# Final normalisation split over three engines, with retimed norm hand-offs, mean matmuls and S5 input stores

A Trainium2 kernel in raw Bass, reviewed for correctness before it was run.

## The reference

~~~python
import math
import jax, jax.numpy as jnp
from jax import lax
import numpy as np
D_MODEL = 2048
BATCH = 1
SEQ = 256
DEPTH = 2
N_MIXERS = 2
N_ATTN_LAYERS = (DEPTH + 1) // 2
N_SSM_LAYERS = DEPTH // 2
N_HEADS = 16
HEAD_DIM = D_MODEL // N_HEADS
DILATED_GROUPS = ((128, 1), (512, 4), (2048, 16))
N_DGROUPS = len(DILATED_GROUPS)
ATTN_BLOCK = 128
QK_COLS = N_DGROUPS * N_HEADS * HEAD_DIM
V_COLS = N_HEADS * HEAD_DIM
ATTN_IN_COLS = 2 * QK_COLS + V_COLS
SSM_GROUP = 16
SSM_NGROUPS = D_MODEL // SSM_GROUP
SSM_STATE = 64
STEP_MIN = 0.001
STEP_MAX = 0.1
D_FF = 5632
CONV_W = 3
EPS = 1e-6
kernel_name = "hybrid_dilated_attn_s5_convffn_adaln"
def rms_norm(x, g):
    xf = x.astype(jnp.float32)
    y = xf * lax.rsqrt(jnp.mean(xf * xf, axis=-1, keepdims=True) + EPS)
    return (y * g.astype(jnp.float32)).astype(x.dtype)
def alibi_slopes():
    return 2.0 ** (-8.0 * jnp.arange(1, N_HEADS + 1, dtype=jnp.float32) / N_HEADS)
def dilated_branch(q, k, v, window, dilation):
    B, T, H, dh = q.shape
    blk = ATTN_BLOCK
    span = window // dilation
    L = -(-T // dilation)
    nb = -(-L // blk)
    Lp = nb * blk
    Tp = Lp * dilation
    def to_classes(a):
        a = jnp.pad(a, ((0, 0), (0, Tp - T), (0, 0), (0, 0)))
        a = a.reshape(B, Lp, dilation, H, dh).transpose(0, 2, 1, 3, 4)
        return a.reshape(B, dilation, nb, blk, H, dh)
    def with_prev(a):
        prev = jnp.pad(a, ((0, 0), (0, 0), (1, 0), (0, 0), (0, 0), (0, 0)))[:, :, :-1]
        return jnp.concatenate([prev, a], axis=3)
    qb = to_classes(q)
    kk = with_prev(to_classes(k))
    vv = with_prev(to_classes(v))
    s = jnp.einsum('brnqhc,brnkhc->brnhqk', qb, kk,
                   preferred_element_type=jnp.float32) * (HEAD_DIM ** -0.5)
    qi = jnp.arange(blk)[:, None]
    kj = jnp.arange(2 * blk)[None, :]
    dist = blk + qi - kj
    nidx = jnp.arange(nb)[:, None, None]
    valid = (dist >= 0) & (dist <= span) & (nidx * blk + kj - blk >= 0)
    bias = -alibi_slopes()[:, None, None] * (dist * dilation).astype(jnp.float32)
    s = jnp.where(valid[:, None], s + bias, -jnp.inf)
    m = jnp.max(s, axis=-1, keepdims=True)
    e = jnp.exp(s - m)
    den = jnp.sum(e, axis=-1, keepdims=True)
    lse = (m + jnp.log(den))[..., 0]
    p = e / den
    o = jnp.einsum('brnhqk,brnkhc->brnqhc', p, vv.astype(jnp.float32))
    o = o.reshape(B, dilation, Lp, H, dh).transpose(0, 2, 1, 3, 4).reshape(B, Tp, H, dh)[:, :T]
    lse = lse.transpose(0, 1, 2, 4, 3).reshape(B, dilation, Lp, H).transpose(0, 2, 1, 3)
    lse = lse.reshape(B, Tp, H)[:, :T]
    return o, lse
def dilated_attention(h, w_in, w_out):
    B, T, _ = h.shape
    proj = h @ w_in
    q, k, v = jnp.split(proj, [QK_COLS, 2 * QK_COLS], axis=-1)
    q = q.reshape(B, T, N_DGROUPS, N_HEADS, HEAD_DIM)
    k = k.reshape(B, T, N_DGROUPS, N_HEADS, HEAD_DIM)
    v = v.reshape(B, T, N_HEADS, HEAD_DIM)
    outs, lses = [], []
    for g, (window, dilation) in enumerate(DILATED_GROUPS):
        o, l = dilated_branch(q[:, :, g], k[:, :, g], v, window, dilation)
        outs.append(o)
        lses.append(l)
    wts = jax.nn.softmax(jnp.stack(lses, axis=0), axis=0)
    o = sum(wts[g][..., None] * outs[g] for g in range(N_DGROUPS))
    return o.reshape(B, T, V_COLS).astype(h.dtype) @ w_out
def _ssm_combine(left, right):
    a1r, a1i, b1r, b1i = left
    a2r, a2i, b2r, b2i = right
    return (a2r * a1r - a2i * a1i,
            a2r * a1i + a2i * a1r,
            a2r * b1r - a2i * b1i + b2r,
            a2r * b1i + a2i * b1r + b2i)
def _s5_core(ug, lb_re, lb_im, bb_re, bb_im, c_re, c_im):
    T = ug.shape[0]
    bu_re = jnp.einsum('tgc,gpc->tgp', ug, bb_re)
    bu_im = jnp.einsum('tgc,gpc->tgp', ug, bb_im)
    ar = jnp.broadcast_to(lb_re, (T,) + lb_re.shape)
    ai = jnp.broadcast_to(lb_im, (T,) + lb_im.shape)
    _, _, xr, xi = lax.associative_scan(_ssm_combine, (ar, ai, bu_re, bu_im), axis=0)
    return jnp.einsum('tgp,gcp->tgc', xr, c_re) - jnp.einsum('tgp,gcp->tgc', xi, c_im)
def s5_mixer(h, w_in, log_step, a_re, a_im, b_re, b_im, c_re, c_im, d_skip, w_gate, w_out):
    B, T, _ = h.shape
    f32 = jnp.float32
    u = (h @ w_in).astype(f32)
    ug = u.reshape(B, T, SSM_NGROUPS, SSM_GROUP)
    step = jnp.exp(log_step.astype(f32))[:, None]
    lr, li = a_re.astype(f32), a_im.astype(f32)
    mag = jnp.exp(lr * step)
    ang = li * step
    lb_re = mag * jnp.cos(ang)
    lb_im = mag * jnp.sin(ang)
    nr, ni = lb_re - 1.0, lb_im
    den = lr * lr + li * li
    coef_re = ((nr * lr + ni * li) / den)[..., None]
    coef_im = ((ni * lr - nr * li) / den)[..., None]
    br, bi = b_re.astype(f32), b_im.astype(f32)
    bb_re = coef_re * br - coef_im * bi
    bb_im = coef_re * bi + coef_im * br
    cr, ci = c_re.astype(f32), c_im.astype(f32)
    y = lax.map(lambda us: _s5_core(us, lb_re, lb_im, bb_re, bb_im, cr, ci), ug)
    y = y.reshape(B, T, D_MODEL) + d_skip.astype(f32) * u
    g = jax.nn.gelu(y).astype(h.dtype)
    g = g * jax.nn.sigmoid(g @ w_gate)
    return g @ w_out
def conv_ffn(h, w_up, conv_w, conv_b, w_down):
    T = h.shape[1]
    a = h @ w_up
    ap = jnp.pad(a, ((0, 0), (CONV_W - 1, 0), (0, 0)))
    a = conv_b + sum(conv_w[j] * ap[:, j:j + T] for j in range(CONV_W))
    gate, up = jnp.split(a, 2, axis=-1)
    return (jax.nn.silu(gate) * up) @ w_down
def setup_inputs(seed: int = 0) -> dict:
    key = jax.random.key(seed)
    ks = iter(jax.random.split(key, 32))
    f32 = jnp.float32
    def nrm(shape, std):
        return std * jax.random.normal(next(ks), shape, f32)
    D, F, G, P, C = D_MODEL, D_FF, SSM_NGROUPS, SSM_STATE, SSM_GROUP
    NA, NB = N_ATTN_LAYERS, N_SSM_LAYERS
    x = nrm((BATCH, SEQ, D), 1.0)
    c = nrm((BATCH, D), 1.0)
    ada_w = nrm((DEPTH, D, 6 * D), 0.3 * D ** -0.5)
    ada_b = nrm((DEPTH, 6 * D), 0.01)
    norm1_g = 1.0 + nrm((DEPTH, D), 0.05)
    norm2_g = 1.0 + nrm((DEPTH, D), 0.05)
    attn_w_in = nrm((NA, D, ATTN_IN_COLS), D ** -0.5)
    attn_w_out = nrm((NA, V_COLS, D), V_COLS ** -0.5)
    ssm_w_in = nrm((NB, D, D), D ** -0.5)
    ssm_log_step = jax.random.uniform(next(ks), (NB, G), f32,
                                      minval=math.log(STEP_MIN), maxval=math.log(STEP_MAX))
    ssm_a_re = -0.5 * jnp.exp(nrm((NB, G, P), 0.05))
    ssm_a_im = jnp.pi * jnp.arange(P, dtype=f32) + nrm((NB, G, P), 0.01)
    ssm_b_re = nrm((NB, G, P, C), (2.0 * C) ** -0.5)
    ssm_b_im = nrm((NB, G, P, C), (2.0 * C) ** -0.5)
    ssm_c_re = nrm((NB, G, C, P), P ** -0.5)
    ssm_c_im = nrm((NB, G, C, P), P ** -0.5)
    ssm_d = nrm((NB, D), 0.5)
    ssm_w_gate = nrm((NB, D, D), D ** -0.5)
    ssm_w_out = nrm((NB, D, D), D ** -0.5)
    ffn_w_up = nrm((DEPTH, D, 2 * F), D ** -0.5)
    ffn_conv_w = nrm((DEPTH, CONV_W, 2 * F), CONV_W ** -0.5)
    ffn_conv_b = nrm((DEPTH, 2 * F), 0.01)
    ffn_w_down = nrm((DEPTH, F, D), F ** -0.5)
    final_norm_g = 1.0 + nrm((D,), 0.05)
    return {"x": x, "c": c, "ada_w": ada_w, "ada_b": ada_b,
            "norm1_g": norm1_g, "norm2_g": norm2_g,
            "attn_w_in": attn_w_in, "attn_w_out": attn_w_out,
            "ssm_w_in": ssm_w_in, "ssm_log_step": ssm_log_step,
            "ssm_a_re": ssm_a_re, "ssm_a_im": ssm_a_im,
            "ssm_b_re": ssm_b_re, "ssm_b_im": ssm_b_im,
            "ssm_c_re": ssm_c_re, "ssm_c_im": ssm_c_im,
            "ssm_d": ssm_d, "ssm_w_gate": ssm_w_gate, "ssm_w_out": ssm_w_out,
            "ffn_w_up": ffn_w_up, "ffn_conv_w": ffn_conv_w, "ffn_conv_b": ffn_conv_b,
            "ffn_w_down": ffn_w_down, "final_norm_g": final_norm_g}
def reference(x, c, ada_w, ada_b, norm1_g, norm2_g, attn_w_in, attn_w_out,
              ssm_w_in, ssm_log_step, ssm_a_re, ssm_a_im, ssm_b_re, ssm_b_im,
              ssm_c_re, ssm_c_im, ssm_d, ssm_w_gate, ssm_w_out,
              ffn_w_up, ffn_conv_w, ffn_conv_b, ffn_w_down, final_norm_g):
    cs = jax.nn.silu(c)
    for i in range(DEPTH):
        j = i // N_MIXERS
        mod = (cs @ ada_w[i] + ada_b[i])[:, None, :]
        sh1, sc1, g1, sh2, sc2, g2 = jnp.split(mod, 6, axis=-1)
        h = rms_norm(x, norm1_g[i]) * (1.0 + sc1) + sh1
        if i % N_MIXERS == 0:
            mix = dilated_attention(h, attn_w_in[j], attn_w_out[j])
        else:
            mix = s5_mixer(h, ssm_w_in[j], ssm_log_step[j], ssm_a_re[j], ssm_a_im[j],
                           ssm_b_re[j], ssm_b_im[j], ssm_c_re[j], ssm_c_im[j],
                           ssm_d[j], ssm_w_gate[j], ssm_w_out[j])
        x = x + g1 * mix
        h = rms_norm(x, norm2_g[i]) * (1.0 + sc2) + sh2
        x = x + g2 * conv_ffn(h, ffn_w_up[i], ffn_conv_w[i], ffn_conv_b[i], ffn_w_down[i])
    return rms_norm(x, final_norm_g)
_drawn_inputs = setup_inputs
def setup_inputs(seed=0):
    import zlib
    import numpy as np
    out = dict(_drawn_inputs(seed))
    spreads = {}
    factors = {'ada_b': 5.044,
     'norm1_g': 8.0,
     'norm2_g': 4.524,
     'ssm_log_step': 64.0,
     'ssm_a_re': 64.0,
     'ssm_a_im': 64.0,
     'ssm_b_re': 64.0,
     'ssm_b_im': 64.0,
     'ssm_c_re': 64.0,
     'ssm_c_im': 64.0,
     'ssm_w_gate': 8.0,
     'ffn_conv_b': 8.0}
    for name, (base, spread) in spreads.items():
        noise = np.random.default_rng([zlib.crc32(name.encode()), seed]).standard_normal(out[name].shape)
        drawn = base * np.exp(spread * noise) if base else spread * noise
        out[name] = __import__('jax').numpy.asarray(drawn.astype(out[name].dtype))
    for name, factor in factors.items():
        out[name] = (out[name] * factor).astype(out[name].dtype)
    return out
~~~

## The kernel before

This version passed the check below.

Parts that the change does not touch are left out, as marked.

~~~python
import functools
import math
from contextlib import ExitStack
import numpy as np
import concourse.bass as bass
from concourse import mybir
F32 = mybir.dt.float32
F32R = mybir.dt.float32r
I32 = mybir.dt.int32
ALU = mybir.AluOpType
ACT = mybir.ActivationFunctionType
AX = mybir.AxisListType
P = 128
D = 2048
T = 256
KT = D // P
HEADS = 16
GROUPS = ((128, 1), (512, 4), (2048, 16))
NG = len(GROUPS)
SCALE = P ** -0.5
F = 5632
FB = F // P
HALF = FB // 2
EPS = 1e-6
SG, SC, SP_ = 128, 16, 64
TILES = SG * SP_ // P
NEG = -1e30
PIECE = 8
HI_FIRST, LO_FIRST = 4, 4
LAG = 4
RAW = 8
S5_RAW = 4
MODW = 1024
FIRST_PARTS = (0, 2, 1, 3)
ROW_FROM = 5
EARLY, EARLY_STEPS = 9, 21
HELD = ("qkv0", "qkv1")
MODB = MODW // P
ADA = 4
WIDE = {"qkv", "ssm_out", "up1a", "up1a_end", "down1a", "up1b", "up1b_end",
        "down1b"}
CHUNK = 4
NCH = T // CHUNK
class Stream:
    def __init__(self, name, base, blocks_before, slots, uses, count, pieces, ring, tight, ada, sum_due, take_due,
                 crossed):
# ... lines 47 to 62 left out
    def number(self, i, j):
        return self.base + i * self.length + j
    def block(self, i, b):
        return self.block0 + i * self.blocks + b
    def landed(self, i, j):
# ... lines 68 to 149 left out
def build(nc, a, out):
    st = plan()
    ctx = ExitStack()
    with ctx:
        def sb(name, shape, dt=F32):
            return ctx.enter_context(nc.sbuf_tensor(name, [P, *shape], dt))
        def bank(name, shape):
            return ctx.enter_context(nc.psum_tensor(name, [P, *shape], F32))
        def sem(name):
            return ctx.enter_context(nc.semaphore(name))
        with nc.sbuf_tensor("before", [P, 2 * HALF * T + 2 * KT * T], F32) as before:
# ... lines 161 to 219 left out
        acc_spare = raw[:, RAW - 1, :]
        t16a, _ = cut(raw_flat, (RAW - 1) * MODW, TILES, SC)
        t16b, _ = cut(raw_flat, (RAW - 2) * MODW, TILES, SC)
        early = [cut(h_flat, (KT + 4 * n) * T, MODW)[0] for n in range(4)]
        early += [cut(a_flat, 0, MODW)[0]] + [ada[:, n, :] for n in range(ADA)]
        partial = [cut(work, o, T)[0] for o in (3584, 3840, 4096, 4352, 4608, 4864, 3072, 5120, 5376, 2048, 2304, 2560,
                                                2816, 5632)]
        partial += [cut(held[:, :], b * T, T)[0] for b in range(14)]
        hf, o = cut(work, 0, 8, T)
        normed, _ = cut(work, 0, KT, T)
        qk, o = cut(work, 0, 2, 6, T)
        v_t, o = cut(work, o, T)
        v_sb, o = cut(work, o, 2, P)
        rel, o = cut(work, o, NG, T)
        s0, o = cut(work, o, NG, P)
        s1, o = cut(work, o, NG, T)
        p_t, o = cut(work, o, 3 * P)
        taps, o = cut(work, 2048, FB, 2, 3)
        tap_b, o = cut(work, o, FB, 2)
# ... lines 239 to 296 left out
        cs_d = nc.dram_tensor("cs_d", [2 * MODW], F32, kind="Internal").ap()
        ef_d = nc.dram_tensor("ef_d", [KT, P, 256], F32, kind="Internal").ap()
        cw_d = nc.dram_tensor("cw_d", [KT, P, 4 * 2 * SC], F32, kind="Internal").ap()
        lam_d = nc.dram_tensor("lam_d", [2, KT, CHUNK * 512], F32, kind="Internal").ap()
        lamr_d = nc.dram_tensor("lamr_d", [KT, 2, SC, CHUNK * 512], F32, kind="Internal").ap()
        tab_d = nc.dram_tensor("tab_d", [KT, P, 512], F32, kind="Internal").ap()
        cp_d = nc.dram_tensor("cp_d", [KT, P, 640], F32, kind="Internal").ap()
        bp_d = nc.dram_tensor("bp_d", [KT, P, 512], F32, kind="Internal").ap()
        u_d = nc.dram_tensor("u_d", [KT, P * T], F32, kind="Internal").ap()
# ... lines 306 to 338 left out
            sem("conv0"), sem("conv1"), sem("silu_ready"), sem("gated_ready"), sem("act_hi"), sem("act_lo"))
        pair = lambda name: [sem(name + "0"), sem(name + "1")]
        ef_in_s, tab_out, cp_in_s, cp_out, lamb_in = (pair("ef_in_s"), pair("tab_out"), [sem(f"cp_in_s{n}") for n in range(3)], [sem(f"cp_out{n}") for n in range(3)],
                                                      pair("lamb_in"))
        tab_link, tab_made, cp_link, cp_made, bp_link, bp_made = (
            sem("tab_link"), sem("tab_made"), sem("cp_link"), sem("cp_made"), sem("bp_link"), sem("bp_made"))
        bp_out = pair("bp_out")
        tab_ld, cp_ld, bp_ld, bst_ld, u_ld = pair("tab_ld"), pair("cp_ld"), pair("bp_ld"), pair("bst_ld"), pair("u_ld")
        u_out, e_done, kb_done, kd_made, cw_clear, cw_made, mag_made = (
            sem("u_out"), sem("e_done"), sem("kb_done"), sem("kd_made"), sem("cw_clear"), sem("cw_made"), sem("mag_made"))
        turned_in, zin_made, scanned, turned_out, x_made, y_done = (
            sem("turned_in"), sem("zin_made"), sem("scanned"), sem("turned_out"), sem("x_made"), sem("y_done"))
        ypre_done, gelu_done, g_hi, g_lo = (
            sem("ypre_done"), sem("gelu_done"), sem("g_hi"), sem("g_lo"))
        conv2, tail_added = sem("conv2"), sem("tail_added")
        q_tail, up_tail = sem("q_tail"), sem("up_tail")
        gf_ready, gm_ready, gg_hi, gg_lo = (
            sem("gf_ready"), sem("gm_ready"), sem("gg_hi"), sem("gg_lo"))
        out_ready, out_done = sem("out_ready"), sem("out_done")
        UPS = {"up0a": 0, "up0a_end": 18, "up0b": 22, "up0b_end": 40,
               "up1a": 44, "up1a_end": 54, "up1b": 66, "up1b_end": 86}
        first_wide_pair = min([UPS[n] for n in UPS if n in WIDE])
        def tails_before(name):
            n = 0
            for s in st.values():
                if s.name == name:
                    return n
                if s.wide and not s.name.startswith(("up", "qkv")):
# ... lines 367 to 385 left out
        def _(sp):
# ... lines 387 to 410 left out
            def weights(name, src, done=0):
                s = st[name]
                def load(i, j):
# ... lines 414 to 422 left out
                    if s.ada:
                        part0 = s.ada[0]
                        for late_by, k in s.parts_at(i, j):
# ... lines 426 to 428 left out
                            if s.name == "gate" and k == 0:
                                sp.wait_ge(ypre_done, KT)
                            wait(sp, ada_used, KT * (part - 4) + k - ADA + 1)
                            source = a["ada_w"][4, k] if name == "qkv1" or late_by and name == "qkv" else (
                                a["ada_t"][i + part0 + late_by - ROW_FROM, k])
                            sp.dma_start(ada[:, k % ADA, :], source).then_inc(ada_in[k % ADA], 16)
                    if name == "qkv0":
                        for e in early_at(j):
# ... lines 437 to 449 left out
            weights("qkv0", lambda i, b: a["w_in"][b // 7, b % 7], done=2)
            weights("qkv1", lambda i, b: a["w_in"][b // 7, b % 7])
            weights("qkv", lambda i, b: a["w_in"][2 * i + 4 + b // 7, b % 7])
            weights("attn_out", lambda i, b: a["w_out"][b])
            ffn(0)
            weights("ssm_in", lambda i, b: a["ssm_w_in"][b])
            weights("gate", lambda i, b: a["ssm_w_gate"][b])
            weights("ssm_out", lambda i, b: a["ssm_w_out"][b])
            ffn(1)
            for q in range(4):
                sp.wait_ge(out_ready, 4 * q + 4)
                sp.dma_start(out[:, 4 * q:4 * q + 4, :], normed[:, 4 * q:4 * q + 4, :]).then_inc(out_done, 16)
            sp.wait_ge(out_done, 64)
        @block.scalar
        def _(act):
            act.dma_start(prep[:, 0:3, :], a["ssm_p"]).then_inc(prep_in, 16)
            act.dma_start(cs_first[0:1], a["c_row"]).then_inc(c_row_in, 16)
            act.wait_ge(c_in, 16)
            act.wait_ge(ones_ready, 1)
            nc.scalar.activation(cs[:], cs[:], ACT.Silu).then_inc(cs_ready, 1)
            act.wait_ge(c_row_in, 16)
            nc.scalar.activation(cs_first[0:1], cs_first[0:1], ACT.Silu).then_inc(row_made, 1)
# ... lines 472 to 476 left out
            act.wait_ge(row_made, 1)
            act.dma_start(cs_d.unsqueeze(0), cs_first[0:1]).then_inc(row_stored, 16)
            act.wait_ge(x_in, 16)
            for k in range(KT):
                nc.scalar.activation(squares[:, k, :], x[:, k, :], ACT.Square).then_inc(first_sq, 1)
            act.wait_ge(consts_in, 16 * 10)
            def high(s):
                def f(i, j):
# ... lines 485 to 487 left out
                    nc.scalar.activation(w_hi[:, j % LAG, 0:nk * P], raw[:, j % s.ring, 0:nk * P],
                                         ACT.Copy).then_inc(hi_ready, 1)
                return f
            def split_first(name, over):
# ... lines 492 to 624 left out
            def plain(name, carry=None, keep=False):
# ... lines 626 to 674 left out
                        return f
                    def store_bp(n):
                        def f(i):
                            act.wait_ge(bp_made, n + 1)
                            act.dma_start(bp_d[n], bp_o[:, n % 2].rearrange("p a b c -> p (a b c)")).then_inc(bp_out[n % 2], 16)
                        return f
                    for n in range(KT):
                        late.setdefault(3 * n, []).append(load_b(n))
                        late.setdefault(3 * n + 5, []).append(store_bp(n))
                return run_steps(act, s.count, s.length, high(s), late, carry=carry, keep=keep)
            def up(name, layer, carry):
                s = st[name]
                pair0 = UPS[name]
                f0 = pair0 - 44 * layer
                def tail(pl, side):
                    def f(i):
                        pair = pair0 + i * (s.blocks // 2) + pl
                        block_ready(s, i, 2 * pl + side)
                        wait(act, conv2, 2 * (pair - first_wide_pair) + side - 1)
                        nc.scalar.activation(whole[:, side, :], proj[side][:, T:2 * T], ACT.Copy).then_inc(up_tail, 1)
                    return f
                def tap2(pl, side):
                    def f(i):
                        pair = pair0 + i * (s.blocks // 2) + pl
                        fb = f0 + i * (s.blocks // 2) + pl
                        if s.wide:
                            act.wait_ge(block_out, s.block(i, 2 * pl + side) + 1)
                        else:
                            block_ready(s, i, 2 * pl + side)
                        wait(act, gated_ready, pair - 1)
                        nc.scalar.activation(conv[:, pl % 2, side, :], whole[:, side, :] if s.wide else proj[side][:, 0:T],
                                             ACT.Identity,
                                             bias=tap_b[:, fb, side:side + 1],
                                             scale=taps[:, fb, side, 2:3]).then_inc(conv0, 1)
                        if side == 1:
                            if s.wide:
                                act.wait_ge(conv2, 2 * (pair - first_wide_pair) + 1)
                            else:
                                act.wait_ge(block_out, s.block(i, 2 * pl) + 1)
# ... lines 714 to 752 left out
            def load_cp(n):
                wait(act, kb_done, n - 1)
                wait(act, cw_made, n - 1)
                act.dma_start(cp[:, n % 2].rearrange("p a b c -> p (a b c)"), cp_d[n]).then_inc(cp_ld[n % 2], 16)
                act.dma_start(bst[:, n % 2].rearrange("p a b c -> p (a b c)"), a["ssm_bs"][n]).then_inc(bst_ld[n % 2], 16)
            def load_bp(n):
                wait(act, e_done, n - 1)
                act.dma_start(bp[:, n % 2].rearrange("p a b c -> p (a b c)"), bp_d[n]).then_inc(bp_ld[n % 2], 16)
            split_first("ssm_in", ffn(0))
            for q in range(2):
                act.wait_ge(bp_out[q], 16 * KT // 2)
            act.wait_ge(mod_ready, 20)
            act.wait_ge(lo_ready, st["ssm_in"].base)
            load_bp(0)
            load_cp(0)
# ... lines 768 to 773 left out
            late = {}
            def take_u(n):
                def f(i):
                    block_ready(s5, i, n)
                    wait(act, ypre_done, n - 3)
                    nc.scalar.activation(u[:, n % 4], proj[n % 2][:, 0:T].rearrange("p (a j) -> p j a", j=CHUNK),
                                         ACT.Copy).then_inc(block_out, 1)
                    act.wait_ge(block_out, s5.block(i, n) + 1)
                    act.dma_start(u_d[n].rearrange("(p f) -> p f", p=P), u[:, n % 4].rearrange("p a b -> p (a b)")
                                  ).then_inc(u_out, 16)
                return f
            def turn_u(n):
                def f(i):
                    act.wait_ge(u_out, 16 * (n + 1))
                    wait(act, e_done, n - 1)
                    act.dma_start(u_rows[:, n % 2], u_d[n].rearrange("(q m a) -> m q a", q=4, a=NCH)).then_inc(u_ld[n % 2], 16)
                return f
            def widen_c(n):
                def f(i):
                    act.wait_ge(cp_ld[n % 2], 16 * (n // 2 + 1))
                    act.wait_ge(cw_clear, 1)
                    wait(act, y_done, n - 1)
                    for g in range(2):
                        rows = slice(g * SP_, (g + 1) * SP_)
                        ins = nc.scalar.activation(
                            c_wide[rows, n % 2, :, :, g * SC:(g + 1) * SC],
                            cp[rows, n % 2, :, 1:5, :].rearrange("p q k (r o) -> p q (k r) o", r=2), ACT.Copy)
                    ins.then_inc(cw_made, 1)
                return f
            def gelu(n):
                def f(i):
                    act.wait_ge(ypre_done, n + 1)
                    wait(act, g_lo, n - 1)
                    nc.scalar.activation(geluo[:, n % 2, :], ypre[:, n % 2, :], ACT.Gelu_apprx_tanh).then_inc(gelu_done, 1)
                    act.wait_ge(gelu_done, n + 1)
                    nc.scalar.activation(a_hi[:, n, :], geluo[:, n % 2, :], ACT.Copy).then_inc(g_hi, 1)
                return f
            def ahead(load, n):
                return lambda i: load(n)
            for n in range(KT):
                late.setdefault(2 * n + (4 if n == KT - 1 else 5), []).append(take_u(n))
                late.setdefault(2 * n + 6, []).append(turn_u(n))
                late.setdefault(2 * n + 9, []).append(widen_c(n))
                if n + 2 < KT:
                    late.setdefault(2 * n + 9, []).append(ahead(load_bp, n + 2))
                    late.setdefault(2 * n + 10, []).append(ahead(load_cp, n + 2))
                    late.setdefault(2 * n + 10, []).append(ahead(load_tab, n + 2))
                late.setdefault(2 * n + 13, []).append(gelu(n))
            carry = run_steps(act, s.count, s.length, high(s), late, done=HI_FIRST + 1, keep=True)
            s = st["gate"]
            late = {}
            def gate(b):
                def f(i):
                    n = i * s.blocks + b
                    block_ready(s, i, b)
                    wait(act, gm_ready, n - 1)
                    nc.scalar.activation(sig[:, b % 2, :], home(s, b), ACT.Sigmoid).then_inc(block_out, 1)
                return f
            def gate_high(b):
                def f(i):
                    n = i * s.blocks + b
                    act.wait_ge(gm_ready, n + 1)
                    nc.scalar.activation(h_hi[:, n, :], gmul[:, b % 2, :], ACT.Copy).then_inc(gg_hi, 1)
                return f
            for b in range(s.blocks):
                late.setdefault(s.end_of[b] + 4, []).append(gate(b))
                late.setdefault(s.end_of[b] + 6, []).append(gate_high(b))
            carry = run_steps(act, s.count, s.length, high(s), late, carry=moved(carry, {4: 3, 5: 3, 7: 4, 9: 5, 11: 5}),
                              keep=True)
            load_taps(1)
            split_first("up1a", plain("ssm_out", sooner(carry, 4), keep=True))
            norm(3, 1, 3 * KT, following="up1a")
            ffn(1)
        @block.vector
        def _(dve):
            V = nc.vector
            links = [0]
            def link(ins):
                links[0] += 1
                ins.then_inc(prep_link, 1)
                dve.wait_ge(prep_link, links[0])
            def exp_small(dst, src, k, r, q):
                magic = 12582912.0
# ... lines 857 to 897 left out
            def inverse_root(number):
                dve.wait_ge(mean_ready, number + 1)
                V.tensor_scalar(meansq, mean_ps, EPS, None, ALU.add).then_inc(norm_link, 1)
                if number:
                    return
# ... lines 903 to 912 left out
            def tile_full(number, k):
                V.scalar_tensor_tensor(out=hf[:, k % 8, :], in0=x[:, k, :], scalar=hscale[:, k:k + 1], in1=rstd_ps,
                                       op0=ALU.mult, op1=ALU.mult).then_inc(norm_full, 1)
            def tile_low(number, mod_layer, shift, k):
                dve.wait_ge(norm_hi, KT * number + k + 1)
                V.scalar_tensor_tensor(out=h_lo[:, k, :], in0=hf[:, k % 8, :],
                                       scalar=mod[:, mod_layer, shift + k:shift + k + 1],
                                       in1=h_hi[:, k, :].bitcast(F32), op0=ALU.add, op1=ALU.subtract).then_inc(norm_lo, 1)
            def tiles(number, mod_layer, shift, k0, nk):
                dve.wait_ge(rstd_out, number + 1)
                for k in range(k0, k0 + nk):
                    if k >= 8:
                        dve.wait_ge(norm_lo, KT * number + k - 7)
                    tile_full(number, k)
                    if k >= k0 + 2:
                        tile_low(number, mod_layer, shift, k - 2)
                tile_low(number, mod_layer, shift, k0 + nk - 2)
                tile_low(number, mod_layer, shift, k0 + nk - 1)
            def take_first(q):
                part = FIRST_PARTS[q]
                cols = slice(part * MODB, (part + 1) * MODB)
                dve.wait_ge(ada_summed, KT * (q + 1))
                V.tensor_tensor(diag, first_ps[q], lane[:].unsqueeze(1).broadcast_to([P, MODB, 32]), ALU.mult
                                ).then_inc(first_link, 1)
                dve.wait_ge(first_link, 2 * q + 1)
                V.tensor_reduce(mod[:, 0, cols], diag, AX.X, ALU.add).then_inc(first_link, 1)
                dve.wait_ge(first_link, 2 * q + 2)
                V.tensor_tensor(mod[:, 0, cols], mod[:, 0, cols], mod_b[:, 0, cols], ALU.add).then_inc(mod_ready, 1)
            def first_scale(half):
                ks = slice(half * KT // 2, (half + 1) * KT // 2)
                dve.wait_ge(mod_ready, 2 * half + 2)
                V.scalar_tensor_tensor(out=hscale[:, ks], in0=mod[:, 0, KT:2 * KT][:, ks], scalar=1.0,
                                       in1=gains[:, 0, ks], op0=ALU.add, op1=ALU.mult).then_inc(scale_made, 1)
                dve.wait_ge(scale_made, half + 1)
            def take_mod(part, done):
                cols = slice(part * MODB, (part + 1) * MODB) if isinstance(part, int) else bass.ds(part * MODB, MODB)
# ... lines 949 to 957 left out
            def low(s):
                def f(i, j):
                    _, _, nk, _ = s.pieces[j]
                    dve.wait_ge(hi_ready, s.number(i, j) + 1)
                    V.tensor_tensor(w_lo[:, j % LAG, 0:nk * P], raw[:, j % s.ring, 0:nk * P],
                                    w_hi[:, j % LAG, 0:nk * P].bitcast(F32), ALU.subtract).then_inc(lo_ready, 1)
                    if s.ada:
                        part = ada_part_done(s.name) + i
# ... lines 966 to 977 left out
                return f
            def split_first(name, over):
                for j in range(LO_FIRST - 1):
                    low(st[name])(0, j)
                    for f in over.pop(j, ()):
                        f()
                for due in sorted(over):
                    for f in over[due]:
                        f()
                low(st[name])(0, LO_FIRST - 1)
            def take_parts(s, late):
                if s.own_part:
                    part0 = s.ada[0]
                    before = ada_part_done(s.name)
                    late.setdefault(s.take_due, []).append(
                        lambda i: take_mod(part0 + i, before + i + 1))
            dve.wait_ge(prep_in, 16)
            R = lambda k: prep[:, k, :]
            lr, li, ls, step, m1, m2, m3, cos, sin, cre, cim, m4, ncre, ncim = (R(k) for k in range(14))
# ... lines 997 to 1067 left out
            dve.wait_ge(first_sq, KT)
            V.tensor_reduce(sumsq[:], squares.rearrange("p k t -> p t k"), AX.X, ALU.add).then_inc(first_sum, 1)
            dve.wait_ge(first_sum, 1)
            dve.wait_ge(consts_in, 16 * 10)
            V.tensor_copy(hscale[:], gains[:, 0, :]).then_inc(coef_made, 1)
            take_first(0)
            inverse_root(0)
# ... lines 1075 to 1085 left out
                take_early(0)
                take_early(1)
                first_scale(1)
                dve.wait_ge(norm_lo, 8)
                for k in range(8, KT):
                    tile_full(0, k)
            def second_low(i):
                for k in range(8, KT):
                    tile_low(0, 0, 0, k)
            def norm(number, mod_layer, shift, after):
                wait(dve, mod_ready, after)
                if shift is None:
                    V.tensor_copy(hscale[:], gains[:, number, :]).then_inc(scale_made, 1)
                else:
                    V.scalar_tensor_tensor(out=hscale[:], in0=mod[:, mod_layer, shift + KT:shift + 2 * KT], scalar=1.0,
                                           in1=gains[:, number, :], op0=ALU.add, op1=ALU.mult).then_inc(scale_made, 1)
                inverse_root(number)
                dve.wait_ge(scale_made, number + 2)
                if shift is not None:
                    tiles(number, mod_layer, shift, 0, KT)
                    return
                dve.wait_ge(rstd_out, number + 1)
                for k in range(KT):
                    V.scalar_tensor_tensor(out=normed[:, k, :], in0=x[:, k, :], scalar=hscale[:, k:k + 1], in1=rstd_ps,
                                           op0=ALU.mult, op1=ALU.mult).then_inc(out_ready, 1)
            def join(b):
                def f(i):
                    head, m = divmod(b, 7)
                    if m == 6:
                        wait(dve, v_turned, head)
                    else:
                        wait(dve, scores_done, head - 1)
                    dve.wait_ge(block_out, 28 + b)
                    dve.wait_ge(piece_done, 28 + b + 1)
                    V.tensor_tensor(v_t if m == 6 else qk[:, head % 2, m, :], proj[b % 2][:, 0:T], partial[b], ALU.add
                                    ).then_inc(block_out, 1)
                return f
            def gather(s, i0, hl, m):
                def f(i):
                    b = 7 * hl + m
                    dst = v_t if m == 6 else qk[:, hl, m, :]
                    dve.wait_ge(q_tail, 14 * (i + i0 - 2) + b + 1)
                    V.tensor_tensor(dst, proj[b % 2][:, 0:T], dst, ALU.add).then_inc(block_out, 1)
                return f
            def softmax(i0, hl):
# ... lines 1131 to 1278 left out
            def up(name, layer, carry):
# ... lines 1280 to 1290 left out
                def taps10(pl, side):
                    def f(i):
# ... lines 1293 to 1304 left out
                        if side == 1:
                            if s.wide:
                                dve.wait_ge(conv2, 2 * (pair - first_wide_pair) + 2)
                            else:
                                dve.wait_ge(block_out, s.block(i, 2 * pl + 1) + 1)
                            dve.wait_ge(silu_ready, pair + 1)
                            wait(dve, act_lo, pair - 1)
                            V.tensor_tensor(gated[:, pl % 2, :], silu[:, pl % 2, :], cv, ALU.mult).then_inc(gated_ready, 1)
                    return f
# ... lines 1314 to 1325 left out
                    carry = up(f"up{layer}{h}", layer, carry)
                    carry = up(f"up{layer}{h}_end", layer, carry)
                    carry = residual(f"down{layer}{h}", layer, 5 * KT, carry, keep=(h == "a" or layer == 0))
                return carry
            last = [f for due in sorted(over) for f in over[due]]
            key, taken, value, head0_low, scores_in, sums_in, head1_low = last
            split_first("up0a", residual("attn_out", 0, 2 * KT, {0: [key], 1: [taken], 2: [value, head0_low, scores_in], 3: [sums_in],
                                                                4: [head1_low]}, keep=True))
            dve.wait_ge(tab_out[0], 16 * KT // 2)
            norm(1, 0, 3 * KT, 10)
            split_first("ssm_in", ffn(0))
            norm(2, 1, 0, 16)
            s = s5 = st["ssm_in"]
            late = {}
            over_ri = lambda v: v.unsqueeze(1).broadcast_to([P, 2, 4, NCH])
            def spread_k(n):
                def f(i):
                    dve.wait_ge(kb_done, n + 1)
                    wait(dve, y_done, n - 1)
                    V.tensor_tensor(kd[:, n % 2],
                                    k_ps[n % 2].rearrange("p (k o) -> p k o", k=CHUNK).unsqueeze(2).broadcast_to([P, CHUNK, 8, SC]),
                                    own[:].unsqueeze(1).unsqueeze(3).broadcast_to([P, CHUNK, 8, SC]),
                                    ALU.mult).then_inc(kd_made, 1)
                return f
            def turn_in(n):
                def f(i):
                    cos_, sin_ = over_ri(tab[:, n % 2, :, 0, :]), over_ri(tab[:, n % 2, :, 1, :])
                    dve.wait_ge(e_done, n + 1)
                    dve.wait_ge(tab_ld[n % 2], 16 * (n // 2 + 1))
                    wait(dve, x_made, n)
# ... lines 1356 to 1359 left out
                    V.tensor_tensor(zin[:, 1], turn_a[:, 1], turn_b[:, 0], ALU.subtract).then_inc(zin_made, 1)
                    dve.wait_ge(mag_made, n + 1)
                    dve.wait_ge(zin_made, 2 * n + 2)
                    for r in range(2):
# ... lines 1364 to 1395 left out
            def gate(b):
                def f(i):
                    n = i * s.blocks + b
                    dve.wait_ge(block_out, s.block(i, b) + 1)
                    dve.wait_ge(gf_ready, n + 1)
                    wait(dve, gg_lo, n - 1)
                    V.tensor_tensor(gmul[:, b % 2, :], gfull[:, b % 2, :], sig[:, b % 2, :], ALU.mult).then_inc(gm_ready, 1)
                return f
            for b in range(s.blocks):
                late.setdefault(s.end_of[b] + 4, []).append(gate(b))
            take_parts(s, late)
            carry = run_steps(dve, s.count, s.length, low(s), late,
                              carry=moved(carry, {4: 3, 5: 3, 6: 3, 7: 4, 8: 5, 10: 5}), keep=True)
            split_first("up1a", residual("ssm_out", 1, 2 * KT, carry, keep=True))
            norm(3, 1, 3 * KT, 22)
            ffn(1)
            norm(4, 1, None, 24)
        @block.gpsimd
        def _(pool):
            G = nc.gpsimd
            def square_step(k, number):
                n = (KT - 1) * (number - 1) + k
                if isinstance(k, int) and k == 0:
                    wait(pool, mean_ready, number)
                    G.tensor_tensor(sumsq[:], x[:, 0, :], x[:, 0, :], ALU.mult).then_inc(sumsq_made, 1)
                else:
                    pool.wait_ge(sumsq_made, n)
                    G.tensor_tensor(square[:], x[:, k, :], x[:, k, :], ALU.mult).then_inc(sq_made, 1)
                    pool.wait_ge(sq_made, n - number + 1)
                    G.tensor_tensor(sumsq[:], sumsq[:], square[:], ALU.add).then_inc(sumsq_made, 1)
            G.memset(zero[:], 0.0)
            G.memset(exponent[:], -0.5)
            G.memset(ones[:], 1.0).then_inc(ones_ready, 1)
            links = [0]
            def link(ins):
                links[0] += 1
                ins.then_inc(ef_link, 1)
                pool.wait_ge(ef_link, links[0])
            R = lambda k: prep[:, k, :]
            m1, m2, m3, cos, sin, cre, cim, ncre, ncim = (R(k) for k in (4, 5, 6, 7, 8, 9, 10, 12, 13))
# ... lines 1436 to 1563 left out
            def whole(b):
                def f(i):
                    n = i * s.blocks + b
                    wait(pool, gm_ready, n - 1)
                    G.tensor_tensor(gfull[:, b % 2, :], a_hi[:, n, :].bitcast(F32), a_lo[:, n, :].bitcast(F32),
                                    ALU.add).then_inc(gf_ready, 1)
                return f
            def gate_low(b):
                def f(i):
                    n = i * s.blocks + b
                    pool.wait_ge(gg_hi, n + 1)
                    G.tensor_tensor(h_lo[:, n, :], gmul[:, b % 2, :], h_hi[:, n, :].bitcast(F32),
                                    ALU.subtract).then_inc(gg_lo, 1)
                return f
            for b in range(s.blocks):
                late.setdefault(s.end_of[b] + 3, []).append(whole(b))
                late.setdefault(s.end_of[b] + 6, []).append(gate_low(b))
            carry = run_steps(pool, s.count, s.length, lambda i, j: None, late, carry=sooner(carry, 2), keep=True)
            residual("ssm_out", 3, carry)
            take_root(3)
            ffn(1, 4)
            take_root(4)
        @block.tensor
        def _(pe):
            mm = nc.tensor.matmul
            def products(s, hi, lo, ready, cross=False):
                def piece(i, j, signals, cut_at=None, rest=False):
                    b, k0, nk, last = s.pieces[j]
                    n = s.number(i, j)
                    held = s.name in HELD
                    first = isinstance(i, int) and i == 0 and b == 0
                    if k0 == 0 or held:
                        wait(pe, block_out, s.block(i, b) - (1, 2, 2, 3, 2, 1)[min(b, 5) if s.crossed else 0])
                    pe.wait_ge(lo_ready, n + 1)
                    o = home(s, b)
# ... lines 1599 to 1650 left out
                                 start=True, stop=True)
                ins.then_inc(mod_summed, 1)
            def sum_parts(s, late):
                if s.name == "qkv1":
                    def f(i):
                        pe.wait_ge(v_ready, 4)
                        sum_part(acc_spare, 4, (ada_used, KT))
                    late.setdefault(s.sum_due, []).append(f)
            def mean(number):
                if number:
                    pe.wait_ge(sumsq_made, (KT - 1) * number)
                    pe.wait_ge(last_squared, number)
                else:
                    pe.wait_ge(first_sum, 1)
                for b in range(2):
                    ins = mm(mean_ps[:, b:b + 1], sumsq[:, b * P:(b + 1) * P], mean_w[:, 0:1], start=True, stop=not number)
                    if number:
                        ins = mm(mean_ps[:, b:b + 1], last_square[:, b * P:(b + 1) * P], mean_w[:, 0:1], start=False,
                                 stop=True)
                ins.then_inc(mean_ready, 1)
            def spread_root(number):
                if number:
                    pe.wait_ge(root_ready, number + 1)
                else:
                    pe.wait_ge(norm_link, 5)
                for b in range(2):
                    ins = mm(rstd_ps[:, b * P:(b + 1) * P], rstd[:, b:b + 1].broadcast_to([P, P]), ident[:],
                             start=True, stop=True)
                ins.then_inc(rstd_out, 1)
            def norm(number):
                mean(number)
                spread_root(number)
# ... lines 1683 to 1848 left out
_OUT = (P, KT, T)
def kernel(**inputs):
# ... lines 1851 to 1856 left out
    L = v["ada_w"].shape[0]
# ... lines 1858 to 1900 left out
    arrays["slopes"] = np.tile(slope.astype(np.float32), (P, 1))
    p = np.arange(P)
    arrays["own"] = (p[:, None] // SC == np.arange(8)[None, :]).astype(np.float32)
    arrays["not_first"] = np.tile((np.arange(NCH) > 0).astype(np.float32), (P, 1))
# ... lines 1905 to 1909 left out
    for name, m in arrays.items():
        maps["in_" + name] = m = np.ascontiguousarray(m)
        aps[name] = nc.dram_tensor("in_" + name, m.shape, F32, kind="ExternalInput").ap()
    out = nc.dram_tensor("out", _OUT, F32, kind="ExternalOutput").ap()
# ... lines 1914 to 1917 left out
~~~

## The change

The change shortens the tail of the kernel and the gaps around each norm. ScalarE multiplies each finished `x` tile by the final gain during `down1b`. After the last root, VectorE scales tiles 0–11, and GpSimd scales tiles 12–15 from an SBUF copy of `rstd_ps`, with stores issued from two queues. The mean matmuls start before the last square is ready, one weight split moves into the wait for the root, and the high/low norm pipeline runs one tile apart instead of two. The second S5 input block is taken earlier, with one store semaphore per parity.

~~~diff
--- before.py
+++ after.py
@@ -33,8 +33,9 @@
 MODW = 1024
 FIRST_PARTS = (0, 2, 1, 3)
 ROW_FROM = 5
 EARLY, EARLY_STEPS = 9, 21
+BY_DVE = 12
 HELD = ("qkv0", "qkv1")
 MODB = MODW // P
 ADA = 4
 WIDE = {"qkv", "ssm_out", "up1a", "up1a_end", "down1a", "up1b", "up1b_end",
@@ -225,9 +226,11 @@
         partial = [cut(work, o, T)[0] for o in (3584, 3840, 4096, 4352, 4608, 4864, 3072, 5120, 5376, 2048, 2304, 2560,
                                                 2816, 5632)]
         partial += [cut(held[:, :], b * T, T)[0] for b in range(14)]
         hf, o = cut(work, 0, 8, T)
-        normed, _ = cut(work, 0, KT, T)
+        normed, o = cut(work, 0, KT, T)
+        rstd_all, _ = cut(work, o, T)
+        xg, _ = cut(h_flat, 0, KT, T)
         qk, o = cut(work, 0, 2, 6, T)
         v_t, o = cut(work, o, T)
         v_sb, o = cut(work, o, 2, P)
         rel, o = cut(work, o, NG, T)
@@ -344,18 +347,19 @@
             sem("tab_link"), sem("tab_made"), sem("cp_link"), sem("cp_made"), sem("bp_link"), sem("bp_made"))
         bp_out = pair("bp_out")
         tab_ld, cp_ld, bp_ld, bst_ld, u_ld = pair("tab_ld"), pair("cp_ld"), pair("bp_ld"), pair("bst_ld"), pair("u_ld")
         u_out, e_done, kb_done, kd_made, cw_clear, cw_made, mag_made = (
-            sem("u_out"), sem("e_done"), sem("kb_done"), sem("kd_made"), sem("cw_clear"), sem("cw_made"), sem("mag_made"))
+            pair("u_out"), sem("e_done"), sem("kb_done"), sem("kd_made"), sem("cw_clear"), sem("cw_made"), sem("mag_made"))
         turned_in, zin_made, scanned, turned_out, x_made, y_done = (
             sem("turned_in"), sem("zin_made"), sem("scanned"), sem("turned_out"), sem("x_made"), sem("y_done"))
         ypre_done, gelu_done, g_hi, g_lo = (
             sem("ypre_done"), sem("gelu_done"), sem("g_hi"), sem("g_lo"))
         conv2, tail_added = sem("conv2"), sem("tail_added")
         q_tail, up_tail = sem("q_tail"), sem("up_tail")
         gf_ready, gm_ready, gg_hi, gg_lo = (
             sem("gf_ready"), sem("gm_ready"), sem("gg_hi"), sem("gg_lo"))
-        out_ready, out_done = sem("out_ready"), sem("out_done")
+        xg_made, rstd_copied = sem("xg_made"), sem("rstd_copied")
+        out_ready, out_rest, out_done = sem("out_ready"), sem("out_rest"), sem("out_done")
         UPS = {"up0a": 0, "up0a_end": 18, "up0b": 22, "up0b_end": 40,
                "up1a": 44, "up1a_end": 54, "up1b": 66, "up1b_end": 86}
         first_wide_pair = min([UPS[n] for n in UPS if n in WIDE])
         def tails_before(name):
@@ -455,12 +459,12 @@
             weights("ssm_in", lambda i, b: a["ssm_w_in"][b])
             weights("gate", lambda i, b: a["ssm_w_gate"][b])
             weights("ssm_out", lambda i, b: a["ssm_w_out"][b])
             ffn(1)
-            for q in range(4):
-                sp.wait_ge(out_ready, 4 * q + 4)
-                sp.dma_start(out[:, 4 * q:4 * q + 4, :], normed[:, 4 * q:4 * q + 4, :]).then_inc(out_done, 16)
-            sp.wait_ge(out_done, 64)
+            for k in range(0, BY_DVE, 4):
+                sp.wait_ge(out_ready, k + 4)
+                sp.dma_start(out[:, k:k + 4, :], normed[:, k:k + 4, :]).then_inc(out_done, 16)
+            sp.wait_ge(out_done, 16 * (BY_DVE // 4 + (KT - BY_DVE) // 2))
         @block.scalar
         def _(act):
             act.dma_start(prep[:, 0:3, :], a["ssm_p"]).then_inc(prep_in, 16)
             act.dma_start(cs_first[0:1], a["c_row"]).then_inc(c_row_in, 16)
@@ -680,8 +684,18 @@
                         return f
                     for n in range(KT):
                         late.setdefault(3 * n, []).append(load_b(n))
                         late.setdefault(3 * n + 5, []).append(store_bp(n))
+                if name == "down1b":
+                    def weigh(b):
+                        def f(i):
+                            k = i * s.blocks + b
+                            act.wait_ge(block_out, s.block(i, b) + 1)
+                            nc.scalar.activation(xg[:, k, :], x[:, k, :], ACT.Copy, scale=gains[:, 4, bass.ds(k, 1)]
+                                                 ).then_inc(xg_made, 1)
+                        return f
+                    for b in range(s.blocks):
+                        late.setdefault(s.end_of[b] + 5, []).append(weigh(b))
                 return run_steps(act, s.count, s.length, high(s), late, carry=carry, keep=keep)
             def up(name, layer, carry):
                 s = st[name]
                 pair0 = UPS[name]
@@ -779,13 +793,13 @@
                     nc.scalar.activation(u[:, n % 4], proj[n % 2][:, 0:T].rearrange("p (a j) -> p j a", j=CHUNK),
                                          ACT.Copy).then_inc(block_out, 1)
                     act.wait_ge(block_out, s5.block(i, n) + 1)
                     act.dma_start(u_d[n].rearrange("(p f) -> p f", p=P), u[:, n % 4].rearrange("p a b -> p (a b)")
-                                  ).then_inc(u_out, 16)
+                                  ).then_inc(u_out[n % 2], 16)
                 return f
             def turn_u(n):
                 def f(i):
-                    act.wait_ge(u_out, 16 * (n + 1))
+                    act.wait_ge(u_out[n % 2], 16 * (n // 2 + 1))
                     wait(act, e_done, n - 1)
                     act.dma_start(u_rows[:, n % 2], u_d[n].rearrange("(q m a) -> m q a", q=4, a=NCH)).then_inc(u_ld[n % 2], 16)
                 return f
             def widen_c(n):
@@ -810,9 +824,9 @@
                 return f
             def ahead(load, n):
                 return lambda i: load(n)
             for n in range(KT):
-                late.setdefault(2 * n + (4 if n == KT - 1 else 5), []).append(take_u(n))
+                late.setdefault(5 if n == 1 else 2 * n + (4 if n == KT - 1 else 5), []).append(take_u(n))
                 late.setdefault(2 * n + 6, []).append(turn_u(n))
                 late.setdefault(2 * n + 9, []).append(widen_c(n))
                 if n + 2 < KT:
                     late.setdefault(2 * n + 9, []).append(ahead(load_bp, n + 2))
@@ -843,8 +857,13 @@
             load_taps(1)
             split_first("up1a", plain("ssm_out", sooner(carry, 4), keep=True))
             norm(3, 1, 3 * KT, following="up1a")
             ffn(1)
+            act.wait_ge(rstd_out, 5)
+            nc.scalar.activation(rstd_all, rstd_ps, ACT.Copy).then_inc(rstd_copied, 1)
+            for n, k in enumerate(range(BY_DVE, KT, 2)):
+                act.wait_ge(out_rest, n + 1)
+                act.dma_start(out[:, k:k + 2, :], normed[:, k:k + 2, :]).then_inc(out_done, 16)
         @block.vector
         def _(dve):
             V = nc.vector
             links = [0]
@@ -923,11 +942,10 @@
                 for k in range(k0, k0 + nk):
                     if k >= 8:
                         dve.wait_ge(norm_lo, KT * number + k - 7)
                     tile_full(number, k)
-                    if k >= k0 + 2:
-                        tile_low(number, mod_layer, shift, k - 2)
-                tile_low(number, mod_layer, shift, k0 + nk - 2)
+                    if k >= k0 + 1:
+                        tile_low(number, mod_layer, shift, k - 1)
                 tile_low(number, mod_layer, shift, k0 + nk - 1)
             def take_first(q):
                 part = FIRST_PARTS[q]
                 cols = slice(part * MODB, (part + 1) * MODB)
@@ -983,9 +1001,8 @@
                         f()
                 for due in sorted(over):
                     for f in over[due]:
                         f()
-                low(st[name])(0, LO_FIRST - 1)
             def take_parts(s, late):
                 if s.own_part:
                     part0 = s.ada[0]
                     before = ada_part_done(s.name)
@@ -1091,24 +1108,23 @@
                     tile_full(0, k)
             def second_low(i):
                 for k in range(8, KT):
                     tile_low(0, 0, 0, k)
-            def norm(number, mod_layer, shift, after):
+            def norm(number, mod_layer, shift, after, following):
                 wait(dve, mod_ready, after)
-                if shift is None:
-                    V.tensor_copy(hscale[:], gains[:, number, :]).then_inc(scale_made, 1)
-                else:
-                    V.scalar_tensor_tensor(out=hscale[:], in0=mod[:, mod_layer, shift + KT:shift + 2 * KT], scalar=1.0,
-                                           in1=gains[:, number, :], op0=ALU.add, op1=ALU.mult).then_inc(scale_made, 1)
+                V.scalar_tensor_tensor(out=hscale[:], in0=mod[:, mod_layer, shift + KT:shift + 2 * KT], scalar=1.0,
+                                       in1=gains[:, number, :], op0=ALU.add, op1=ALU.mult).then_inc(scale_made, 1)
                 inverse_root(number)
+                low(st[following])(0, LO_FIRST - 1)
                 dve.wait_ge(scale_made, number + 2)
-                if shift is not None:
-                    tiles(number, mod_layer, shift, 0, KT)
-                    return
-                dve.wait_ge(rstd_out, number + 1)
-                for k in range(KT):
-                    V.scalar_tensor_tensor(out=normed[:, k, :], in0=x[:, k, :], scalar=hscale[:, k:k + 1], in1=rstd_ps,
-                                           op0=ALU.mult, op1=ALU.mult).then_inc(out_ready, 1)
+                tiles(number, mod_layer, shift, 0, KT)
+            def last_norm():
+                inverse_root(4)
+                dve.wait_ge(xg_made, KT)
+                dve.wait_ge(rstd_out, 5)
+                for k in range(0, BY_DVE, 2):
+                    V.tensor_tensor(normed[:, k:k + 2, :], xg[:, k:k + 2, :], rstd_ps.unsqueeze(1).broadcast_to([P, 2, T]),
+                                    ALU.mult).then_inc(out_ready, 2)
             def join(b):
                 def f(i):
                     head, m = divmod(b, 7)
                     if m == 6:
@@ -1331,11 +1347,11 @@
             key, taken, value, head0_low, scores_in, sums_in, head1_low = last
             split_first("up0a", residual("attn_out", 0, 2 * KT, {0: [key], 1: [taken], 2: [value, head0_low, scores_in], 3: [sums_in],
                                                                 4: [head1_low]}, keep=True))
             dve.wait_ge(tab_out[0], 16 * KT // 2)
-            norm(1, 0, 3 * KT, 10)
+            norm(1, 0, 3 * KT, 10, "up0a")
             split_first("ssm_in", ffn(0))
-            norm(2, 1, 0, 16)
+            norm(2, 1, 0, 16, "ssm_in")
             s = s5 = st["ssm_in"]
             late = {}
             over_ri = lambda v: v.unsqueeze(1).broadcast_to([P, 2, 4, NCH])
             def spread_k(n):
@@ -1406,11 +1422,11 @@
             take_parts(s, late)
             carry = run_steps(dve, s.count, s.length, low(s), late,
                               carry=moved(carry, {4: 3, 5: 3, 6: 3, 7: 4, 8: 5, 10: 5}), keep=True)
             split_first("up1a", residual("ssm_out", 1, 2 * KT, carry, keep=True))
-            norm(3, 1, 3 * KT, 22)
+            norm(3, 1, 3 * KT, 22, "up1a")
             ffn(1)
-            norm(4, 1, None, 24)
+            last_norm()
         @block.gpsimd
         def _(pool):
             G = nc.gpsimd
             def square_step(k, number):
@@ -1582,8 +1598,13 @@
             residual("ssm_out", 3, carry)
             take_root(3)
             ffn(1, 4)
             take_root(4)
+            pool.wait_ge(xg_made, KT)
+            pool.wait_ge(rstd_copied, 1)
+            for k in range(BY_DVE, KT, 2):
+                G.tensor_tensor(normed[:, k:k + 2, :], xg[:, k:k + 2, :], rstd_all.unsqueeze(1).broadcast_to([P, 2, T]),
+                                ALU.mult).then_inc(out_rest, 1)
         @block.tensor
         def _(pe):
             mm = nc.tensor.matmul
             def products(s, hi, lo, ready, cross=False):
@@ -1656,18 +1677,20 @@
                         pe.wait_ge(v_ready, 4)
                         sum_part(acc_spare, 4, (ada_used, KT))
                     late.setdefault(s.sum_due, []).append(f)
             def mean(number):
-                if number:
+                halves = [(mean_ps[:, b:b + 1], slice(b * P, (b + 1) * P)) for b in range(2)]
+                if not number:
+                    pe.wait_ge(first_sum, 1)
+                    for to, tokens in halves:
+                        ins = mm(to, sumsq[:, tokens], mean_w[:, 0:1], start=True, stop=True)
+                else:
                     pe.wait_ge(sumsq_made, (KT - 1) * number)
+                    for b, (to, tokens) in enumerate(halves):
+                        mm(to, sumsq[:, tokens], mean_w[:, 0:1], start=(b == 0), stop=False)
                     pe.wait_ge(last_squared, number)
-                else:
-                    pe.wait_ge(first_sum, 1)
-                for b in range(2):
-                    ins = mm(mean_ps[:, b:b + 1], sumsq[:, b * P:(b + 1) * P], mean_w[:, 0:1], start=True, stop=not number)
-                    if number:
-                        ins = mm(mean_ps[:, b:b + 1], last_square[:, b * P:(b + 1) * P], mean_w[:, 0:1], start=False,
-                                 stop=True)
+                    for b, (to, tokens) in enumerate(halves):
+                        ins = mm(to, last_square[:, tokens], mean_w[:, 0:1], start=False, stop=(b == 1))
                 ins.then_inc(mean_ready, 1)
             def spread_root(number):
                 if number:
                     pe.wait_ge(root_ready, number + 1)
~~~

## The check

The check is the build for the chip, then a run in the instruction-level simulator with its race detector on. The run must end, and the outputs must be finite and agree with the reference within bounds. The ways it can end:

A. it passes
B. a data race: two accesses to the same memory (SBUF, PSUM or DRAM) that nothing orders, a PSUM bank conflict among them
C. a semaphore race: a wait that different increments can meet, or an increment or clear that is not ordered with a wait and can change what the wait sees
D. deadlock or hang: instructions wait on each other for ever, whether the build finds the cycle, the simulator stops, or the run times out
E. NaN or inf turns up in an output or on the way
F. wrong values: finite, but they differ from the reference by more than the check allows
G. a read of memory that was never written or still holds another tile's data, or an access out of bounds
H. the build refuses the kernel: no space, an operand or instruction that the hardware rules do not allow, or a check of the builder such as low-precision accumulation
I. the chip stops the program with an error

## The review, before the run

**Final norm, PSUM (least trusted).** `rstd_ps` gains a second reader. ScalarE runs `act.wait_ge(rstd_out, 5)` and then `activation(rstd_all, rstd_ps, ACT.Copy)`. VectorE runs `dve.wait_ge(rstd_out, 5)` and then six `tensor_tensor` operations that read `rstd_ps`. VectorE's other wait, `xg_made` at KT, is met by ScalarE operations that precede the copy. Both engines are therefore released by the same PE increment and read the same bank and quadrants together.

`rstd_copied` is awaited only by GpSimd, so nothing orders the two reads. The Trainium skill's PSUM page counts a ScalarE read against a VectorE read of one bank × quadrant as a collision, even with no write. In the old code shown, only VectorE reads `rstd_ps`. A detector limited to pairs with a write would let this through. One that checks bank use would stop here.

**Mean matmuls.** The two columns of `mean_ps` become one group. `start=(b == 0)` clears the bank's bits, so column 1 is overwritten by its first matmul. Both second matmuls then add, and `stop` comes on the last. The values are right.

The first pair now waits only for `sumsq_made`, so it may run while VectorE is still on residual 15. That is harmless if no other live reader uses the `mean_ps` bank. The allocation and `take_due` are not shown, so a late `take_mod` in that bank is a smaller doubt.

**`xg` over `h_flat`.** It covers the first KT·T columns. The `weigh` step waits `block_out >= s.block(i, b) + 1` in `down1b`. That follows the PE's `up1b_end` matmuls through program order and the residual. The down products use the activations, not `h`. Sixteen increments meet both waits for KT.

**Step order in `weigh`.** At `end_of[b] + 5`, ScalarE has already issued `high` for that step. A VectorE residual due at or before that step can run. A later due step would deadlock, which is unlikely.

**`normed` and `rstd_all`.** They take work columns 0–4095 and 4096–4351. Existing cuts reach 5888, so there is space. They are written after `rstd_out` reaches 5, which follows the earlier users through the mean and root chain. VectorE and GpSimd write disjoint tiles.

**Output counts.** `out_ready` reaches 12 in steps of 2, against waits for 4, 8 and 12. `out_rest` reaches 2. `out_done` receives 3 + 2 transfers, so 80, against `16 * (3 + 2)`. An increment of 2 on a compute instruction appears nowhere else in the code shown, so a small build risk remains.

**`u_out` pair.** `take_u(0)` and `take_u(1)` can now be in flight together, on separate semaphores. `take_u(n + 2)` comes after `turn_u(n)` has waited for `16 * (n // 2 + 1)`. The slot `n % 4` and `u_d[n]` stay distinct. Block 1 needs no block from this stage drained first, so the early take cannot block the PE.

**Moved `low`.** All three `split_first` calls are followed by a `norm` that names the same stage. Piece 3 is split once and in order. It needs `hi_ready` for piece 3, which the old VectorE order already obtained before the norm. The mean does not need this low piece.

**`tiles` with lag 1.** Lows 0–14 run inside the loop and 15 after it, so the count is unchanged. The guard `norm_lo >= KT * number + k - 7` still protects the eight `hf` slots.

**Shapes and numerics.** The broadcasts match `[P, 2, T]`. VectorE has one PSUM input and GpSimd none. The product `(x·g)·rstd` keeps its order.

Chances: A 38%, B 44%, C 3%, D 5%, E 1%, F 2%, G 1%, H 5%, I 1%.

Forecast: B

## The result

The version failed with a data race.

~~~text
PsumBankConflict: PSUM bank conflict (core 0): DVE READ(pout) and the earlier Activation READ(pout) both use PSUM bank 7, partitions 0-31, and nothing orders them: the earlier instruction is Activation instruction #1978 and engine DVE is only synchronized with Activation instructions through #1977. Two engines may not access one 2048-byte PSUM bank within the same 32-partition quadrant at the same time, reads included and whether or not their bytes overlap (here partitions 0-127 on Activation and 0-127 on DVE): the bank is one single-ported RAM per partition and the hardware does not arbitrate. On trn2 the NEFF runs to completion and NRT reports TRAINIUM_NC_ERROR_TYPE_PSUM_COLLISION (NRT_EXEC_COMPLETED_WITH_ERR, code 1004), a colliding read can return corrupted data and a colliding Activation or DVE write is mostly dropped; measured for every pairing of a PE write, an Activation read or write and a DVE read or write in one block, clean across quadrants and across banks. Order the two with a semaphore wait, or put them on different banks. (neuron-cc's scheduler fences such pairs, in a pass concourse does not run; Tile serializes the accesses to each PSUM bank.)
Prior Instruction I-8097 : ACT Activation wait:S[rstd_out]>=5 out=[dt.float32@work_set+4096:[[6016, 128], [1, 256]]] in=[dt.float32@pout_set+256:[[512, 128], [1, 256]], 0, 1, 0] func=ActivationFunctionType.Copy  update:S[rstd_copied]++1
Current Instruction I-14488 : DVE TensorTensor out=[dt.float32@work_set:[[6016, 128], [1, 512]]] in=[dt.float32@before_set+11264:[[19456, 128], [1, 512]], dt.float32@pout_set+256:[[512, 128], [0, 2], [1, 256]]] op=AluOpType.mult  update:S[out_ready]+=2
~~~

## Why

The fault lies in the new tail, where `rstd_ps` has two readers on different engines. ScalarE runs

`act.wait_ge(rstd_out, 5)`
`nc.scalar.activation(rstd_all, rstd_ps, ACT.Copy).then_inc(rstd_copied, 1)`

and VectorE, in `last_norm`, runs

`dve.wait_ge(xg_made, KT)`
`dve.wait_ge(rstd_out, 5)`

followed by six `V.tensor_tensor` operations with `rstd_ps.unsqueeze(1).broadcast_to([P, 2, T])` as second input.

The operands in the message match these lines. `before` is 2·HALF·T + 2·KT·T = 11264 + 8192 = 19456 elements per partition. The input `before_set+11264` is therefore the start of `xg`. The output `work_set` without an offset is the start of `normed`, so the VectorE instruction is the first trip, k = 0. The ScalarE output `work_set+4096` is KT·T, the start of `rstd_all`. Both instructions read `pout_set+256`, 256 columns of PSUM bank 7, on all 128 partitions.

The order of events is as follows. PE's `spread_root(4)` raises `rstd_out` to 5, and that single increment releases both engines. It orders each read after the PE write, but it does not order the reads against each other.

VectorE's other wait, `xg_made` at KT, is met by ScalarE's `weigh` steps. Those steps precede the copy in ScalarE's program. This agrees with the tool's statement that DVE is synchronised "with Activation instructions through #1977" while the copy is #1978. The copy does signal its end with `rstd_copied`, but in the code shown only GpSimd waits for it: `pool.wait_ge(rstd_copied, 1)`.

In the old code VectorE's final loop also read `rstd_ps`. ScalarE's copy of it is new, so the pair arose with this change.

No repair is shown. The smallest one the evidence supports (not run) is one line in `last_norm` before its loop:

`dve.wait_ge(rstd_copied, 1)`

It orders all six VectorE reads after the ScalarE copy. These reads then cannot overlap the copy's read of the bank, so it removes this collision and does more than satisfy the checker. `rstd_copied` is incremented once in the code shown.

The wait adds no cycle there. The copy needs `rstd_out` at 5, and that chain depends on `inverse_root(4)`, which VectorE has already issued. ScalarE has also passed its `weigh` steps by then, and VectorE waits for those anyway. The cost is that VectorE's first product waits for one copy of 256 columns per partition.

Letting VectorE read `rstd_all` after the same wait would also remove the pair, since VectorE would no longer read the bank there (not run).

The stop named no other part of the change: the mean matmuls, the moved `low`, the one-tile lag in `tiles`, the `u_out` pair and the earlier `take_u(1)`. The failing pair involves none of those lines. The output is not a cause either, since `rstd_all` and `normed` occupy separate columns of `work`.

The evidence does not settle whether the version would pass with the wait added. The run stopped at this conflict, so the output values and the later instructions were not shown to be right.

## On a chip

It would probably do harm on a chip. The tool message and the Trainium skill's page "PSUM — Partial Sum Buffer" both state that a ScalarE read and a VectorE read of one bank and quadrant at the same time collide: the run ends with status 1004 and colliding reads can return wrong data. The code releases both reads from one increment, so overlap is likely, but no timing on a chip is shown.

## The review in hindsight

The review found the fault and chose the right letter. The deciding step was to ask who waits for the copy's own signal: "`rstd_copied` is awaited only by GpSimd, so nothing orders the two reads." It also saw that `xg_made` does not help, because the operations that meet it precede the copy. The tool's #1977 and #1978 agree with that.

One real weakness is the 38% left on A. The review allowed for "A detector limited to pairs with a write". The same paragraph had already cited the PSUM rule that counts a read against a read, and the check names PSUM bank conflicts under data races. With the two waits quoted and no other ordering found, B deserved much more.

A smaller doubt was settled by the run. The review saw a small build risk in an increment of 2 on a compute instruction. The message prints `update:S[out_ready]+=2` on the VectorE instruction that the simulator reached.

## What to carry to other kernels

When a change gives a PSUM value a second reader on another engine, treat the two reads as a pair that needs ordering, even if the columns are only read. A common wait on the producer orders each reader after the write and does nothing between the readers. If one reader makes an SBUF copy, check that every other engine's read or write of the bank is ordered with that copy, for example by a wait on the copy's semaphore, and check by bank and 32-partition quadrant, not by bytes.
